# A change to a kernel

A Trainium2 kernel in Tile. Each change is traced through the code before it is run; then its result is given, and at the end why.

## The inputs

From the reference program:

~~~python
D_MODEL = 1024
BATCH = 1
SEQ = 2048
DEPTH = 1
D_MIX = D_MODEL
ATT_HEADS = 8
HEAD_DIM = 64
D_ATT = ATT_HEADS * HEAD_DIM
D_CONV = D_MIX - D_ATT
DILATED_PATTERNS = ((128, 1), (512, 4), (2048, 16))
ROPE_THETA = 500000.0
ROT_DIM = HEAD_DIM // 4
CONV_WIDTH = 31
N_MEM = 256
XATT_HEADS = 4
XATT_HEAD_DIM = D_MODEL // XATT_HEADS
D_FF = 4 * D_MODEL
D_IN = 3 * D_ATT + 2 * D_CONV
EPS = 1e-6
NEG_INF = -1e30
kernel_name = "hybrid_dilated_swa_conformer_encoder"
_drawn_inputs = setup_inputs
def setup_inputs(seed: int = 0) -> dict:
    key = jax.random.key(seed)
    ks = jax.random.split(key, 20)
    f32 = jnp.float32
    def w(k, shape, fan_in):
        return jax.random.normal(k, shape, f32) * (fan_in ** -0.5)
    def gain(k, shape):
        return 1.0 + 0.02 * jax.random.normal(k, shape, f32)
    return {
        "x": jax.random.normal(ks[0], (BATCH, SEQ, D_MODEL), f32),
        "mem": jax.random.normal(ks[1], (BATCH, N_MEM, D_MODEL), f32),
        "norm_mix_g": gain(ks[2], (DEPTH, D_MODEL)),
        "w_in": w(ks[3], (DEPTH, D_MODEL, D_IN), D_MODEL),
        "conv_w": w(ks[4], (DEPTH, CONV_WIDTH, D_CONV), CONV_WIDTH),
        "conv_b": 0.02 * jax.random.normal(ks[5], (DEPTH, D_CONV), f32),
        "conv_ln_g": gain(ks[6], (DEPTH, D_CONV)),
        "conv_ln_b": 0.02 * jax.random.normal(ks[7], (DEPTH, D_CONV), f32),
        "w_out": w(ks[8], (DEPTH, D_MIX, D_MODEL), D_MIX),
        "norm_x_g": gain(ks[9], (DEPTH, D_MODEL)),
        "norm_mem_g": gain(ks[10], (DEPTH, D_MODEL)),
        "w_xq": w(ks[11], (DEPTH, D_MODEL, D_MODEL), D_MODEL),
        "w_xk": w(ks[12], (DEPTH, D_MODEL, D_MODEL), D_MODEL),
        "w_xv": w(ks[13], (DEPTH, D_MODEL, D_MODEL), D_MODEL),
        "w_xo": w(ks[14], (DEPTH, D_MODEL, D_MODEL), D_MODEL),
        "norm_mlp_g": gain(ks[15], (DEPTH, D_MODEL)),
        "w_up": w(ks[16], (DEPTH, D_MODEL, D_FF), D_MODEL),
        "w_down": w(ks[17], (DEPTH, D_FF, D_MODEL), D_FF),
        "norm_final_g": gain(ks[18], (D_MODEL,)),
    }
def setup_inputs(seed=0):
    import zlib
    import numpy as np
    out = dict(_drawn_inputs(seed))
    spreads = {}
    factors = {'norm_mix_g': 5.658,
     'conv_b': 3.518,
     'conv_ln_g': 5.356,
     'conv_ln_b': 6.51,
     'norm_x_g': 8.0,
     'norm_mem_g': 8.0,
     'norm_mlp_g': 9.89,
     'norm_final_g': 8.463}
    for name, (base, spread) in spreads.items():
        noise = np.random.default_rng([zlib.crc32(name.encode()), seed]).standard_normal(out[name].shape)
        drawn = base * np.exp(spread * noise) if base else spread * noise
        out[name] = __import__('jax').numpy.asarray(drawn.astype(out[name].dtype))
    for name, factor in factors.items():
        out[name] = (out[name] * factor).astype(out[name].dtype)
    return out
~~~

## The kernel

This version passes the check below. Parts that the changes do not touch are left out, as marked.

~~~python
import math
from contextlib import ExitStack
from itertools import chain, islice
import numpy as np
import concourse.bass as bass
from concourse import mybir
from concourse.masks import make_identity
F32 = mybir.dt.float32
F32R = mybir.dt.float32r
F16 = mybir.dt.float16
BF16 = mybir.dt.bfloat16
I32 = mybir.dt.int32
AF = mybir.ActivationFunctionType
ALU = mybir.AluOpType
AX = mybir.AxisListType
PSUM = bass.MemoryType.PSUM
DRAM = bass.MemoryType.DRAM
P = 128
S = 2048
D = 1024
H = 8
HD = 64
DATT = 512
DCONV = 512
CW = 31
NMEM = 256
XH = 4
DFF = 4096
EPS = 1e-6
BIG = 1e30
KC = D // P
NG = S // 512
PADI = 16
ROW = 66
VW = 130
VR = 8 * VW
GV = {"mix": 0, "x": 8, "mlp": 16, "final": 24, "conv_b": 32, "ln_g": 36, "ln_b": 40}
def f(ap):
    return ap.bitcast(F32)
def hybrid_layer(ctx, tc, A, out):
    nc = tc.nc
    ACT, DVE, POOL, PE = nc.scalar, nc.vector, nc.gpsimd, nc.tensor
    def pool(name, space=None, stack=ctx, side="left"):
        kw = {"reuse_waits": "tile", "side": side} if space is None else {"space": space}
        return stack.enter_context(tc.tile_pool(name=name, bufs=1, **kw))
    def dma(o, i, q=None):
        (q or nc.sync).dma_start(o, i)
    dr = pool("dram", DRAM)
    top = pool("top", side="right")
    top.tile([P, 296], F32, name="tpad")
# ... lines 51 to 54 left out
    def ps(kind, name, shape=(P, 512), dtype=F32):
        if isinstance(banks[kind], str):
            kind = banks[kind]
        n = turn.get(kind, 0)
        turn[kind] = n + 1
        return psp.tile(list(shape), dtype, tag=f"bank{banks[kind][n % len(banks[kind])]}", name=name)
    last = {}
    def after(stack, *names):
        for nm in names:
            if nm in last:
                stack.enter_context(tc.issue_after(last[nm].ins))
    def pinned(gen, *names):
        while True:
            with ExitStack() as st:
                after(st, *names)
                if next(gen, st) is st:
                    return
            yield
    def weave(main, *sides):
        due = [0.0] * len(sides)
        for _ in main:
            for i, (side, rate) in enumerate(sides):
                due[i] += rate
                while due[i] >= 1:
                    due[i] -= 1
                    next(side, None)
    def drain(*gens):
        for g in gens:
            for _ in g:
                pass
    kscr = dr.tile([2, HD, H, 16, 160], F32R, name="kscr")
    qscr = dr.tile([2, HD, H, S], F32R, name="qscr")
    qfar = dr.tile([2, HD, H, 16, P], F32R, name="qfar")
    vtok = dr.tile([256 + S + 256, VR], F16, name="vtok")
    uscr = [dr.tile([P, 2080], F32, name=f"uscr{c}") for c in range(4)]
    xscr = [dr.tile([P, S], F32, name=f"xscr{k}") for k in range(KC)]
    cscr = [dr.tile([P, S], F32, name=f"cscr{c}") for c in range(4)]
    oscr = [[dr.tile([S, 2 * ROW], F32, name=f"oscr{p}_{q}") for q in (1, 2)] for p in range(4)]
    cath = [dr.tile([P, S], F32R, name=f"cath{k}") for k in range(KC)]
    catl = [dr.tile([P, S], F32R, name=f"catl{k}") for k in range(KC)]
    ascr = dr.tile([XH, P, KC, NMEM], F32, name="ascr")
    bscr = dr.tile([KC, P, KC, P], F32, name="bscr")
    ident = cst.tile([P, P], F32, name="ident")
    make_identity(nc, ident)
    ones = cst.tile([P, 4], F32, name="ones")
    DVE.memset(ones, 1.0)
    zero = cst.tile([P, 64], F32, name="zero")
    DVE.memset(zero, 0.0)
    mhalf = cst.tile([P, 1], F32, name="mhalf")
    DVE.memset(mhalf, -0.5)
    gv = cst.tile([P, 64], F32, name="gv")
    gm = cst.tile([P, 8], F32, name="gm")
    vinv = cst.tile([P, 4], F32, name="vinv")
    vmul = cst.tile([P, 4], F32, name="vmul")
    cw = cst.tile([P, 4, 32], F32, name="cw")
    rmem = cst.tile([P, 4], F32, name="rmem")
    cst.tile([P, 56], F32, name="cpad")
    lin = ExitStack()
    def setup0():
        mvec = t2("mvec", F32, (8, P))
        dma(mvec, A["norm_mem_g"][0].rearrange("(k p) -> k p", p=P))
        pm = ps("c", "pmvec")
        PE.transpose(pm[:, 0:8], mvec, ident[0:8, 0:8])
        ACT.copy(gm, pm[:, 0:8])
# ... lines 119 to 134 left out
    def gain(key, k):
        if key == "mem":
            return gm[:, k:k + 1]
        c = GV[key] + k
        return gv[:, c:c + 1]
    def rstd_col(dst, ss_ps, n, stat):
        v = stat.tile([P, 8], F32, tag="st_v", name="st_v", bufs=2)
        t = stat.tile([P, 8], F32, tag="st_t", name="st_t", bufs=2)
        DVE.tensor_scalar(v[:, :n], ss_ps, 1.0 / D, EPS, op0=ALU.mult, op1=ALU.add)
        newton_rsqrt(dst, v[:, :n], t[:, :n])
    def newton_rsqrt(dst, v, t):
        POOL.tensor_tensor(dst, v, mhalf.to_broadcast([P, v.shape[1]]), op=ALU.pow)
        DVE.tensor_tensor(t, dst, dst, op=ALU.mult)
        DVE.scalar_tensor_tensor(t, t, -0.5, v, op0=ALU.mult, op1=ALU.mult)
        DVE.scalar_tensor_tensor(dst, t, 1.5, dst, op0=ALU.add, op1=ALU.mult)
    def bcast_rows(dst_ps, col, n):
        for j in range(n):
            PE.transpose(dst_ps[:, j * P:(j + 1) * P], col[:, j:j + 1].to_broadcast([P, P]), ident)
    def wsplit2(wp, raw, name, bufs=2, shape=(P, 8, P), lo_eng=None):
        hi = wp.tile(list(shape), F32R, tag="whi", name=f"whi_{name}", bufs=bufs)
        lo = wp.tile(list(shape), F32R, tag="wlo", name=f"wlo_{name}", bufs=bufs)
        ACT.copy(hi, raw)
        (lo_eng or DVE).tensor_tensor(lo, raw, f(hi), op=ALU.subtract)
        return hi, lo
    def wcols(w, c0, n=P, rows=None):
        v = w.rearrange("(k p) m -> p k m", p=P)
        return v[:, :, c0:c0 + n] if rows is None else v[:, rows[0]:rows[1], c0:c0 + n]
    def mm3(o, lh, ll, rh, rl, first, end):
        PE.matmul(o, lh, rh, start=first, stop=False)
        PE.matmul(o, lh, rl, start=False, stop=False)
        last["pe"] = PE.matmul(o, ll, rh, start=False, stop=end)
    w_in, w_out = A["w_in"][0], A["w_out"][0]
    w_xq, w_xk, w_xv, w_xo = (A[n][0] for n in ("w_xq", "w_xk", "w_xv", "w_xo"))
    w_up, w_down = A["w_up"][0], A["w_down"][0]
    def conv_unit(c, n, alloc):
        u = alloc("u", (P, 542), f"cu{c}_{n}")
        dma(u, uscr[c][:, 512 * n:512 * n + 542])
        acc = alloc("acc", (P, 512), f"cacc{c}_{n}")
        DVE.tensor_scalar(acc, u[:, 0:512], cw[:, c, 0:1], gain("conv_b", c), op0=ALU.mult, op1=ALU.add)
        for t in range(1, CW):
            DVE.scalar_tensor_tensor(acc, u[:, t:t + 512], cw[:, c, t:t + 1], acc, op0=ALU.mult, op1=ALU.add)
            if t % 4 == 0:
                yield
        dma(cscr[c][:, 512 * n:512 * (n + 1)], acc)
        yield
    def conv_ln(n, alloc):
        sl = slice(512 * n, 512 * (n + 1))
        cs = []
        for c in range(4):
            t = alloc(f"cs{c}", F32, f"lc{n}_{c}")
            dma(t, cscr[c][:, sl])
            cs.append(t)
        sm = alloc("sum", F32, f"lsum{n}")
        q = alloc("q", F32, f"lq{n}")
        col = [alloc(f"col{i}", F32, f"lcol{n}{i}", (P, 4)) for i in range(3)]
        def colsum(key):
            pc = ps("c", f"lps{n}{key}")
            for j in range(4):
                last["pe"] = PE.matmul(pc[:, j:j + 1], sm[:, j * P:(j + 1) * P], ones[:, 0:1], start=True, stop=True)
            return pc[:, 0:4]
        DVE.tensor_tensor(sm, cs[0], cs[1], op=ALU.add)
        DVE.tensor_tensor(sm, sm, cs[2], op=ALU.add)
        DVE.tensor_tensor(sm, sm, cs[3], op=ALU.add)
        yield
        yield
        DVE.tensor_scalar(col[0], colsum("m"), -1.0 / DCONV, None, op0=ALU.mult)
        yield
        rb = ps("c", f"lrb{n}")
        bcast_rows(rb, col[0], 4)
        for c in range(4):
            DVE.tensor_tensor(cs[c], cs[c], rb, op=ALU.add)
        ACT.activation(sm, cs[0], AF.Square)
        for c in range(1, 4):
            ACT.activation(q, cs[c], AF.Square)
            DVE.tensor_tensor(sm, sm, q, op=ALU.add)
        yield
        yield
        yield
        DVE.tensor_scalar(col[1], colsum("v"), 1.0 / DCONV, EPS, op0=ALU.mult, op1=ALU.add)
        yield
        newton_rsqrt(col[0], col[1], col[2])
        yield
        rb2 = ps("c", f"lrc{n}")
        bcast_rows(rb2, col[0], 4)
        for c in range(4):
            DVE.tensor_tensor(cs[c], cs[c], rb2, op=ALU.mult)
        yield
        for c in range(4):
            ACT.activation(cs[c], cs[c], AF.Silu, bias=gain("ln_b", c), scale=gain("ln_g", c))
        for c in range(4):
            th_ = alloc("hi", F32R, f"lh{n}_{c}")
            tl_ = alloc("lo", F32R, f"ll{n}_{c}")
            ACT.copy(th_, cs[c])
            POOL.tensor_tensor(tl_, cs[c], f(th_), op=ALU.subtract)
            dma(f(cath[4 + c][:, sl]), f(th_))
            dma(f(catl[4 + c][:, sl]), f(tl_))
            yield
# ... lines 232 to 236 left out
    XH_ = {}
    XL_ = {}
    def xpool(part, i, n, name, shape=(P, 2, 512), dtype=F32R):
        return xna[n].tile(list(shape), dtype, tag=f"x{part}{i}", name=name)
    def xtiles(n):
        for i in range(KC // 2):
            for part, dst in (("h", XH_), ("l", XL_)):
                t = xpool(part, i, n, f"x{part}{i}_{n}")
                dst[2 * i, n], dst[2 * i + 1, n] = t[:, 0], t[:, 1]
    def load_nat(sp, src, name, bufs=10):
        t = [sp.tile([P, 512], F32, tag="nat", name=f"{name}_{e}", bufs=bufs) for e in range(2)]
        for e in range(2):
            dma(t[e], src[:, 512 * e:512 * e + 512])
        return t
    def nat_cols(t, k):
        return t[k // 4][:, (k % 4) * P:(k % 4 + 1) * P]
    def sumsq(sp, t, ss, j, n):
        for e in range(2):
            q = sp.tile([P, 512], BF16, tag="junk", name="junk", bufs=1)
            ACT.activation(q, t[e], AF.Square, accum_out=ss[:, n * e + j:n * e + j + 1])
    def rstd_nat(sp, nat, name):
        n = len(nat)
        ss = sp.tile([P, 8], F32, tag="ss", name=f"ss{name}", bufs=2)
        for j in range(n):
            sumsq(sp, nat[j], ss, j, n)
        r = sp.tile([P, 4], F32, tag="rs", name=f"rs{name}", bufs=2)
        DVE.tensor_tensor(ss[:, 0:n], ss[:, 0:n], ss[:, n:2 * n], op=ALU.add)
        rstd_col(r[:, 0:n], ss[:, 0:n], n, sp)
        return r
    def xprep(sp, n):
# ... lines 267 to 271 left out
        rbs = sp.tile([P, 512], F32, tag="rbs", name=f"rbs{n}", bufs=1)
        ACT.copy(rbs, rb)
        yield
        for k in range(KC):
# ... lines 276 to 278 left out
            xt = sp.tile([P, 512], F32, tag="xt", name=f"xts{n}_{k}", bufs=2)
            DVE.tensor_copy(xt, pt)
            dma(xscr[k][:, 512 * n:512 * (n + 1)], xt)
            xv = sp.tile([P, 512], F32, tag="xv", name=f"xv{n}_{k}", bufs=2)
# ... lines 283 to 286 left out
    def t2(name, dtype=F32, shape=(P, 512)):
        return lp.tile(list(shape), dtype, tag="t2", name=name, bufs=8)
    def memory(sp):
# ... lines 290 to 307 left out
        rbm = sp.tile([P, 2, NMEM], F32, tag="rbm", name="rbm")
# ... lines 309 to 312 left out
        def wtiles(name, shape=(P, 8, P)):
            i = cnt[0] % 4
            cnt[0] += 1
            if i < 2:
                return [wp.tile(list(shape), dt, tag=t, name=f"m{t}_{name}", bufs=2)
                        for t, dt in (("raw", F32), ("whi", F32R), ("wlo", F32R))]
            return [xpool(q, j, 2, f"m{q}{j}_{name}", shape, dt)
                    for q, j, dt in (("h", i - 2, F32), ("h", i, F32R), ("l", i, F32R))]
        def split(src, name, shape=(P, 8, P)):
            raw, hi, lo = wtiles(name, shape)
            dma(raw, src)
            ACT.copy(hi, raw)
            DVE.tensor_tensor(lo, raw, f(hi), op=ALU.subtract)
            return hi, lo
        def proj(w, name, th, tl):
            for j in range(KC):
                wh, wl = split(wcols(w, j * P), f"{name}{j}")
                pt = ps("mm", f"p{name}{j}")[:, 0:256]
                for k in range(KC):
                    mm3(pt, wh[:, k, :], wl[:, k, :], mh[k // 4][:, k % 4, :], ml[k // 4][:, k % 4, :],
                        k == 0, k == KC - 1)
                hv, lv = th[j // 4][:, j % 4, :], tl[j // 4][:, j % 4, :]
                ACT.copy(hv, pt)
                DVE.tensor_tensor(lv, pt, f(hv), op=ALU.subtract)
                yield
        def ttiles(name):
            return [[xpool(q, 2 + i, 3, f"t{q}{name}{i}", (P, 4, NMEM)) for i in range(2)] for q in "hl"]
# ... lines 340 to 390 left out
    def run(gens, steps):
        live = list(zip(gens, steps))
        while live:
            for g in list(live):
                for _ in range(g[1]):
                    if next(g[0], live) is live:
                        live.remove(g)
                        break
    def linear(wh, wl, n):
        pt = ps("mm", "lin")
        drain(linear_steps(pt, wh, wl, n))
        return pt
    def linear_steps(pt, wh, wl, n):
        for k in range(KC):
            mm3(pt, wh[:, k, :], wl[:, k, :], XH_[k, n], XL_[k, n], k == 0, k == KC - 1)
            if k < KC - 1:
                yield
    def pipeline(*units):
        next(units[0])
        next(units[0])
        if len(units) > 1:
            next(units[1])
        for i, u in enumerate(units):
            if i + 1 < len(units):
                next(units[i + 1])
            if i + 2 < len(units):
                next(units[i + 2])
            yield from u
    def glu(c, ns, fine=False):
        sig = {}
        def unit(x, c0):
            raw = wp.tile([P, 8, P], F32, tag="raw", name=f"raw_{x}{c}{ns[0]}", bufs=2)
            dma(raw, wcols(w_in, c0))
            yield
            wh, wl = wsplit2(wp, raw, f"{x}{c}{ns[0]}", lo_eng=POOL)
            yield
            for n in ns:
                pt = ps("mm", "lin")
                for _ in linear_steps(pt, wh, wl, n):
                    if fine:
                        yield
                if x == "g":
                    sig[n] = t2(f"sig{c}_{n}")
                    ACT.activation(sig[n], pt, AF.Sigmoid)
                else:
                    u = t2(f"u{c}_{n}")
                    last["dve"] = DVE.tensor_tensor(u, pt, sig[n], op=ALU.mult)
                    dma(uscr[c][:, 15 + 512 * n:15 + 512 * (n + 1)], u)
                yield
        return unit("g", 3 * DATT + DCONV + c * P), unit("a", 3 * DATT + c * P)
    def vscale():
        for pr in range(4):
# ... lines 443 to 452 left out
            with ExitStack() as st:
# ... lines 454 to 457 left out
                v = top.tile([P, 4], F32, tag="vs", name=f"vs{pr}", bufs=2)
# ... lines 459 to 465 left out
    def lin_v(g, ns):
        raws = []
        for e in range(2):
            raws.append(wp.tile([P, 8, P], F32, tag="raw", name=f"raw_v{g}{e}", bufs=2))
            dma(raws[e], wcols(w_in, 2 * DATT + 256 * g + P * e))
        yield
        wh = lbv.tile([P, 8, 256], F32R, tag="wvh", name=f"wvh{g}{ns[0]}")
        wl = lbv.tile([P, 8, 256], F32R, tag="wvl", name=f"wvl{g}{ns[0]}")
# ... lines 474 to 483 left out
        for t in range(4 * ns[0], 4 * ns[-1] + 4):
# ... lines 485 to 489 left out
            st = lbv.tile([P, 4, VW], F16, tag="vst", name=f"vst{g}_{t}", bufs=6)
# ... lines 491 to 499 left out
    def segs(c):
        o, p = [], 0
        while p < P:
            h, d = divmod(c * P + p, 48)
            m = min(48 - d, P - p)
            o.append((p, h, 16 + d, m))
            p += m
        return o
    def lin_qk(isq, c):
# ... lines 509 to 511 left out
        raw = wp.tile([P, 8, P], F32, tag="raw", name=f"raw_{nm}", bufs=2)
        if c == "r":
# ... lines 514 to 517 left out
            hi = wp.tile([P, 8, P], F32R, tag="whi", name=f"whi_{nm}", bufs=2)
            lo = wp.tile([P, 8, P], F32R, tag="wlo", name=f"wlo_{nm}", bufs=2)
# ... lines 520 to 530 left out
        yield
        def store(d, t, tail, q=None):
            if c != "r":
                for p, h, d0, m in segs(c):
                    dma(f(d[(slice(d0, d0 + m), h) + tail]), f(t[p:p + m]), q)
            else:
                v = d[(slice(0, 16), slice(0, H)) + tail]
                dma(f(v.rearrange("d h s -> (d h) s" if len(tail) == 1 else "d h r i -> (d h) r i")), f(t), q)
        w = 64 if isq else 80
        for n in range(NG):
            hf = n // 2
            i0 = 0 if isq or hf else PADI
            if n % 2 == 0:
                far = [lbk.tile([P, 16, 80], F32R, tag=f"st{x}", name=f"st{x}_{nm}{hf}", bufs=2)[:, :, 0:w] for x in "hl"]
# ... lines 545 to 577 left out
            if n % 2:
                for z, t in enumerate(far):
                    store((qfar if isq else kscr)[z], t, (slice(0, 16), slice(w * hf, w * hf + w)),
                          None if z or isq else nc.scalar)
            yield
    def ln_tiles(pl):
        def alloc(role, dtype, name, shape=(P, 512)):
            if role[:3] == "col":
                return pl.tile(list(shape), F32, tag="cl_" + role, name=name)
            if role[:2] == "cs":
                return pl.tile(list(shape), F32, tag="u" if role[2] < "2" else "acc", name=name, bufs=2)
            return pl.tile(list(shape), dtype, tag="vr", name=name, bufs=2)
        return alloc
    def conv_units(pl, n, cs=range(4)):
        for c in cs:
            yield from conv_unit(c, n, lambda role, shape, name: pl.tile(list(shape), F32, tag=role, name=name, bufs=2))
    def conv(pl, n):
        yield from pinned(conv_units(pl, n), "dve")
        yield from conv_ln(n, ln_tiles(pl))
    def both(*gens):
        for _ in zip(*gens):
            yield
        drain(*gens)
    def edges():
        zrow = wp.tile([16, 1, VR], F16, tag="raw", name="zrow", bufs=2)
        DVE.memset(zrow, 0.0)
        zb = zrow.to_broadcast([16, 16, VR])
        for t0 in (0, 256 + S):
            dma(vtok[t0:t0 + 256].rearrange("(q x) e -> q x e", q=16), zb)
        for c in range(4):
            dma(uscr[c][:, 0:15], zero[:, 0:15])
            dma(uscr[c][:, 15 + S:2080], zero[:, 0:17])
    with ExitStack() as st:
# ... lines 611 to 619 left out
        early01 = (0, 1)
        units = list(chain(glu(0, early01), glu(1, early01)))
        units += [lin_qk(isq, c) for c in ("r", 0, 1, 2) for isq in (False, True)]
        steps = pipeline(*units, *glu(2, early01), lin_v(0, alln), *glu(3, early01), lin_v(1, alln))
        next(steps)
        later = chain(xprep(sp, 2), xprep(sp, 3))
        weave(islice(steps, 7), (later, 2.5))
        drain(later)
    edges()
    vsc = vscale()
    with ExitStack() as st:
        lbk = pool("lin_k", stack=st)
        cu = pool("conv0", stack=st)
        conv0 = pinned(conv_units(cu, 0, (0, 1)), "dve")
        weave(islice(steps, 31), (vsc, 0.42), (conv0, 0.5))
        drain(vsc, conv0)
        next(steps)
    with ExitStack() as st:
        lbv = pool("lin_v", stack=st)
        cu = pool("conv0b", stack=st)
        conv0 = pinned(conv_units(cu, 0, (2, 3)), "dve")
        for _ in range(4):
            next(steps)
        weave(islice(steps, 8), (conv0, 1))
        for _ in range(4):
            next(steps)
        weave(steps, (conv0, 1.2))
        drain(conv0)
    early.close()
    kq = pool("att_keys", side="right")
    aq = pool("att_q", side="right")
    mask = pool("mask", side="right").tile([P, 6 * 256 + P], F32, name="mask")
    dma(mask, A["masks"])
    wk = pool("att_work", side="right")
    wk.tile([P, 144], F32, name="wpad")
    def att_probs(pat, m, so, dst, mn):
        nk = dst.shape[1]
        last["dve"] = DVE.tensor_tensor_reduce(dst, so, mask[:, 256 * m:256 * m + nk], 1.0, 3e38, ALU.add, ALU.min, mn)
        last["act"] = ACT.activation(dst, dst, AF.Exp, bias=mn, scale=-1.0)
    def att_turn(sm):
        pt = ps("T", "pt", (P, 4, P))
        for j in range(4):
            last["pe"] = PE.transpose(pt[:, j, :], sm[:, j, :], ident)
        ph = wk.tile([P, 4, P], F16, tag="ph", name="ph", bufs=3)
        pl = wk.tile([P, 4, P], F16, tag="pl", name="pl", bufs=3)
        ACT.copy(ph, pt)
        DVE.tensor_tensor(pl, pt, ph, op=ALU.subtract)
        return ph, pl
    def att_pv(o, th_, tl_, vv, first, end):
        PE.matmul(o, th_, vv[:, 0:HD + 1], start=first, stop=False)
        PE.matmul(o[:, 0:HD], th_, vv[:, HD + 2:VW], start=False, stop=False)
        last["pe"] = PE.matmul(o, tl_, vv[:, 0:HD + 1], start=False, stop=end)
    def low_parts(pl, n, bufs, tag):
        t = [pl.tile([P, n], F32R, tag=f"{tag}{i}", name=f"{tag}{i}") for i in range(bufs)]
        for x in t:
            POOL.memset(f(x[64:P]), 0.0)
        return t
    def load_keys(h, p):
        k = None
        if p:
            k = kq.tile([P, 16, 64], F32R, tag="k", name=f"k{p}{h}", bufs=2)
            dma(f(k), f(kscr[:, :, h].rearrange("x d r i -> (x d) r i")[:, :, 32 * p:32 * p + 64]))
        qh = kq.tile([P, 512], F32R, tag="qh", name=f"qh{p}{h}", bufs=2)
        ql = qlow[h % 2]
        cols = slice(512 * p, 512 * p + 512)
        for x in range(2):
            dma(f(qh[64 * x:64 * x + 64]), f(qscr[0, :, h, cols]))
        dma(f(ql[0:64]), f(qscr[1, :, h, cols]))
        return k, (qh, ql)
    def far_keys(p2_, h):
        k = p2_.tile([P, 16, 144], F32R, tag="k3", name=f"k3_{h}", bufs=2)
        dma(f(k), f(kscr[:, :, h].rearrange("x d r i -> (x d) r i")[:, :, 0:144]))
        return k
    def far_q(h, e):
        t = kq.tile([P, 1024], F32R, tag="k", name=f"qh3_{h}{e}", bufs=2)
        ql = qlow3[e]
        for x, d in ((0, t[0:64]), (0, t[64:P]), (1, ql[0:64])):
            dma(f(d), f(qfar[x, :, h, 8 * e:8 * e + 8, :].rearrange("d r i -> d (r i)")))
        return t, ql
    def att_far(p2_, h, k, vt, q):
        pr, hh = divmod(h, 2)
        o8 = {}
        def unit(rq, qh, ql):
            if rq % 2 == 0:
                o8[0] = p2_.tile([P, 8, ROW], F32, tag="o3", name=f"o3_{h}{rq}", bufs=2)
            o2 = o8[0]
            os_ = o2[:, 4 * (rq % 2):4 * (rq % 2) + 4]
            sm = wk.tile([P, 4, P], F32, tag="sm", name="sm", bufs=3)
            sg = []
            for g in range(2):
                sg.append(ps("S", "s3"))
                for e in range(2):
                    z = 2 * g + e
                    o = sg[g][:, 256 * e:256 * e + 256]
                    kv = k[:, 4 * rq + 2 * g:4 * rq + 2 * g + 2, PADI:PADI + P]
                    PE.matmul(o, qh[:, P * z:P * z + P], kv, start=True, stop=False)
                    last["pe"] = PE.matmul(o, ql[:, P * z:P * z + P], kv, start=False, stop=True)
            for z in range(4):
                o = sg[z // 2][:, 384 * (z % 2):384 * (z % 2) + P]
                att_probs(2, 6, o, sm[:, z], os_[:, z, HD + 1:HD + 2])
            yield
            ph, pl = att_turn(sm)
            yield
            opt = ps("O", "opt3", (P, 4, HD + 1))
            for z in range(4):
                att_pv(opt[:, z], ph[:, z], pl[:, z], vt[2][:, 4 * rq + z, hh * VW:(hh + 1) * VW], True, True)
            if rq % 2:
                ACT.copy(os_[:, :, 0:HD + 1], opt)
            else:
                DVE.tensor_copy(os_[:, :, 0:HD + 1], opt)
            if rq % 2:
                dma(oscr[pr][1].rearrange("(p r) (h e) -> p r h e", r=16, h=2)[:, 4 * rq - 4:4 * rq + 4, hh], o2,
                    nc.scalar)
        for rq in range(4):
            if rq == 0:
                q[1] = far_q(h, 1)
            yield unit(rq, *(x[:, 512 * (rq % 2):512 * (rq % 2) + 512] for x in q[rq // 2]))
            if rq == 2 and h < H - 1:
                q[0] = far_q(h + 1, 0)
    def combine(p, pr, o0):
        ld = aq.tile([P, 2, 4, 2, ROW], F32, tag="ld", name=f"ld{p}{pr}")
        for i in range(2):
            dma(ld[:, i].rearrange("p j h e -> p j (h e)"),
                oscr[pr][i][512 * p:512 * (p + 1)].rearrange("(j p) e -> p j e", p=P))
        yield
        yield
        if p == 0:
            for _ in range(2 if pr < 3 else 1):
                yield
        sm_ = top.tile([P, 5, 8], F32, tag="csm", name=f"csm{p}{pr}")
        e3 = top.tile([P, 3, 4, 2], F32, tag="ce", name=f"ce{p}{pr}")
        mm_ = sm_[:, 0].rearrange("p (j h) -> p j h", h=2)
        W = POOL
        with ExitStack() as st:
            after(st, "dve")
            DVE.tensor_tensor(mm_, ld[:, 0, :, :, HD + 1], ld[:, 1, :, :, HD + 1], op=ALU.min)
            DVE.tensor_tensor(mm_, mm_, o0[:, :, :, HD + 1], op=ALU.min)
        W.tensor_tensor(e3[:, 0], mm_, o0[:, :, :, HD + 1], op=ALU.subtract)
        for i in range(2):
            W.tensor_tensor(e3[:, 1 + i], mm_, ld[:, i, :, :, HD + 1], op=ALU.subtract)
        yield
        with ExitStack() as st:
            after(st, "act")
            ACT.activation(e3, e3, AF.Exp)
        d3 = sm_[:, 1:4].rearrange("p q (j h) -> p q j h", h=2)
        W.tensor_tensor(d3[:, 0], e3[:, 0], o0[:, :, :, HD], op=ALU.mult)
        for i in range(2):
            W.tensor_tensor(d3[:, 1 + i], e3[:, 1 + i], ld[:, i, :, :, HD], op=ALU.mult)
        dn = sm_[:, 4]
        W.tensor_tensor(dn, sm_[:, 1], sm_[:, 2], op=ALU.add)
        W.tensor_tensor(dn, dn, sm_[:, 3], op=ALU.add)
        yield
        with ExitStack() as st:
            after(st, "dve")
            DVE.reciprocal(dn, dn)
        d2 = dn.rearrange("p (j h) -> p j h", h=2)
        for i in range(3):
            W.tensor_tensor(e3[:, i], e3[:, i], d2, op=ALU.mult)
        at = aq.tile([P, 4, 2, HD], F32, tag="cat", name=f"cat{p}{pr}")
        for i in range(3):
            src = ld[:, i - 1, :, :, 0:HD] if i else o0[:, :, :, 0:HD]
            W.tensor_tensor(src if i else at, src, e3[:, i].unsqueeze(3).to_broadcast([P, 4, 2, HD]), op=ALU.mult)
            if i:
                W.tensor_tensor(at, at, src, op=ALU.add)
        yield
        yield
        ct = [aq.tile([P, 512], F32R, tag=f"ct{x}", name=f"ct{x}{p}{pr}") for x in "hl"]
        with ExitStack() as st:
            after(st, "pe", "act", "dve")
            pt = ps("T", f"catT{p}{pr}")
            for j in range(4):
                PE.transpose(pt[:, j * P:(j + 1) * P], at[:, j].rearrange("p h d -> p (h d)"), ident)
            vs = vinv[:, pr:pr + 1]
            ACT.activation(ct[0], pt, AF.Copy, scale=vs)
            DVE.scalar_tensor_tensor(ct[1], pt, vs, f(ct[0]), op0=ALU.mult, op1=ALU.subtract)
        for t, d in zip(ct, (cath, catl)):
            dma(f(d[pr][:, 512 * p:512 * (p + 1)]), f(t))
        yield
    def att_units(p, far, then):
        keys = q3 = None
        if far:
            keys, q3 = far_keys(far, 0), [far_q(0, 0), None]
        vt = {}
        def load_v(pr):
            es = slice(pr * 2 * VW, (pr + 1) * 2 * VW)
            if far:
                vt[2] = far.tile([P, 16, 2 * VW], F16, tag="v3", name=f"v3_{pr}")
                dma(vt[2], vtok[256:256 + S, es].rearrange("(i r) e -> i r e", r=16))
            vt[1] = aq.tile([P, 4, 2, 2 * VW], F16, tag="v2", name=f"v2_{p}{pr}")
            for c in range(2):
                src = vtok[512 * (p + c):512 * (p + c) + 512, es].rearrange("(i a b) e -> b a i e", a=4, b=4)
                for b in range(4):
                    dma(vt[1][:, b, c], src[b])
            vt[0] = aq.tile([P, 5, 2 * VW], F16, tag="v1", name=f"v1_{p}{pr}")
            for c in range(5):
                t0 = 256 + 512 * p + P * c - 64
                dma(vt[0][:, c], vtok[t0:t0 + P, es].rearrange("(i r) e -> r i e", r=16))
        def unit(pr, hh, pat, g, k, q_, os_, opt):
            sp_ = ps("S", "s")
            sm = wk.tile([P, 4, P], F32, tag="sm", name="sm", bufs=3)
            probs = []
            for z in range(2):
                blk = 2 * g + z
                if pat == 0:
                    qs = slice(P * blk, P * blk + P)
                    kv = k[:, :, 8 * blk + 12:8 * blk + 28].rearrange("p r (c i) -> p c r i", c=2)
                    m = 0 if 4 * p + blk == 0 else (2 if 4 * p + blk == 15 else 1)
                else:
                    qs = slice(blk, 512, 4)
                    kv = k[:, blk:16:4, 0:64].rearrange("p r (c i) -> p c r i", c=2)
                    m = 3 if p == 0 else (5 if p == NG - 1 else 4)
                o = sp_[:, 256 * z:256 * z + 256]
                for x in range(2):
                    last["pe"] = PE.matmul(o, q_[x][:, qs], kv, start=x == 0, stop=x == 1)
                probs.append((pat, m, o, sm[:, 2 * z:2 * z + 2].rearrange("p c q -> p (c q)"),
                              os_[:, blk, hh, HD + 1:HD + 2]))
            for a in probs:
                att_probs(*a)
            yield
            ph, pl = att_turn(sm)
            yield
            if g == 0:
                opt.append(ps("O", "opt", (P, 4, HD + 1)))
            for z in range(2):
                blk = 2 * g + z
                for c in range(2):
                    vv = vt[1][:, blk, c] if pat else vt[0][:, blk + c]
                    att_pv(opt[0][:, blk], ph[:, 2 * z + c], pl[:, 2 * z + c], vv[:, hh * VW:(hh + 1) * VW],
                           c == 0, c == 1)
            if g:
                if hh:
                    ACT.copy(os_[:, :, hh, 0:HD + 1], opt[0])
                else:
                    DVE.tensor_copy(os_[:, :, hh, 0:HD + 1], opt[0])
            if g and hh and pat:
                dma(oscr[pr][0][512 * p:512 * (p + 1)].rearrange("(p b) e -> p b e", b=4),
                    os_.rearrange("p b h e -> p b (h e)"), nc.scalar)
            if g and hh and not pat:
                then(pr, os_)
                if pr < H // 2 - 1:
                    load_v(pr + 1)
        for pr in range(H // 2):
            if pr == 0:
                load_v(0)
            K = [load_keys(2 * pr + hh, p) for hh in range(2)]
            o0 = aq.tile([P, 4, 2, ROW], F32, tag="o0", name=f"o0_{p}{pr}", bufs=2)
            o1 = None
            for hh in range(2):
                k, q_ = K[hh]
                if far:
                    h, k = 2 * pr + hh, keys
                    if h < H - 1:
                        keys = far_keys(far, h + 1)
                    yield from att_far(far, h, k, vt, q3)
                if hh == 0:
                    o1 = (far if far and pr % 2 else aq).tile([P, 4, 2, ROW], F32, tag="o1", name=f"o1_{p}{pr}")
                for pat in (1, 0):
                    opt = []
                    for g in range(2):
                        yield unit(pr, hh, pat, g, k, q_, o1 if pat else o0, opt)
    def att(p, far=None):
        comb = iter(())
        def then(pr, o0):
            nonlocal comb
            drain(comb)
            comb = combine(p, pr, o0)
            next(comb)
        a = b = None
        for u in chain(att_units(p, far, then), (None, None)):
            if u:
                next(u)
            yield
            if a:
                next(a)
            if b:
                next(b, None)
            next(comb, None)
            yield
            a, b = u, a
        for _ in comb:
            yield
    turn_w = [0]
    def wpost(src, name, shape=(P, 8, P)):
        raw = wp.tile(list(shape), F32, tag="raw", name=f"raw_{name}", bufs=2)
        dma(raw, src)
        n = turn_w[0]
        turn_w[0] += 1
        return wsplit2(wq if n % 4 > 1 else wp, raw, name, shape=shape)
    wout = {}
    def ahead(m):
        raw = wp.tile([P, 8, P], F32, tag="raw", name=f"raw_o0{m}", bufs=2)
        dma(raw, wcols(w_out, m * P))
        yield
        wout[m] = wsplit2(wp, raw, f"o0{m}")
        turn_w[0] += 1
        yield
    banks.update(mm=(0, 1), S=(3, 4), T=(5, 6), O=(7, 2), c="T")
    qlow = low_parts(kq, 512, 2, "ql")
    with ExitStack() as st:
        p2_ = pool("att_far", stack=st, side="right")
        p2_.tile([P, 16, 144], F32R, tag="k3", name="k3", bufs=2)
        qlow3 = low_parts(p2_, 1024, 2, "ql3")
        p2_.tile([P, 176], F32, name="farpad")
        rest = pinned(pipeline(*(u for c in range(4) for u in glu(c, (2, 3), True)), ahead(0), ahead(1)), "pe")
# ... lines 924 to 926 left out
        def ln_alloc(role, dtype, name, shape=(P, 512)):
            if role[:3] == "col":
                return top.tile(list(shape), F32, tag="cl_" + role, name=name)
            if role in ("cs0", "cs1"):
                if not c01:
                    c01.append(aq.tile([P, 2, 512], F32, tag="ld", name="lc01"))
                return c01[0][:, int(role[2])]
            if role in ("cs2", "cs3", "sum"):
                return aq.tile(list(shape), F32, tag={"cs2": "cth", "cs3": "ctl", "sum": "cat"}[role], name=name)
            return t2(name, dtype)
        ln0 = pinned(conv_ln(0, ln_alloc), "pe")
        first = pinned(att(0, p2_), "pe")
        weave(islice(first, 50), (ln0, 0.33), (rest, 0.8))
        drain(ln0)
        weave(islice(first, 74), (rest, 0.8))
        drain(rest)
    lin.close()
    banks.update(mm=(0, 1, 2), O=(7,))
    wq = pool("w_post", side="right")
    xp_ = pool("post_x")
    zp = pool("post_z")
    yp = pool("post_y")
    pp = pool("post")
    cv = pool("conv")
    def tmp(name, bufs=4, dtype=F32, shape=(P, 512)):
        return pp.tile(list(shape), dtype, tag="tmp", name=name, bufs=bufs)
    def xpair(q, j, name):
        return xp_.tile([P, 2, 512], F32R, tag=f"x{q}{j}", name=name)
    def ytile(q, k, name, dtype=F32R):
        return yp.tile([P, 512], dtype, tag=f"y{q}{k}", name=name)
    def add_sq(hsl, ssum, first):
        if first:
            ACT.activation(ssum, hsl, AF.Square)
        else:
            q = tmp("sq")[:, 0:hsl.shape[1]]
            ACT.activation(q, hsl, AF.Square)
            DVE.tensor_tensor(ssum, ssum, q, op=ALU.add)
    def ssum_tile(name):
        return pp.tile([P, 512], F32, tag="ssum", name=f"ssum{name}", bufs=2)
    def rstd_from(ssum):
        pc = ps("c", "nps")
        n = ssum.shape[1] // P
        for j in range(n):
            PE.matmul(pc[:, j:j + 1], ssum[:, j * P:(j + 1) * P], ones[:, 0:1], start=True, stop=True)
        r = top.tile([P, 8], F32, tag="nr", name="nr", bufs=2)
        rstd_col(r[:, 0:n], pc[:, 0:n], n, top)
        return r
    cats = {}
    def load_cat(p, half):
        d = cats.setdefault(p, {})
        for j in range(2):
            for q, src in (("h", cath), ("l", catl)):
                t = xpair(q, 2 * half + j, f"cat{q}{p}{half}{j}")
                for e in range(2):
                    d[q, 4 * (1 - half) + 2 * j + e] = t[:, e]
        for j in range(2):
            if j == 0 or half == 0 or p:
                load_pair(p, half, j)
    def load_pair(p, half, j):
        for q, src in (("h", cath), ("l", catl)):
            for e in range(2):
                k = 4 * (1 - half) + 2 * j + e
                dma(f(cats[p][q, k]), f(src[k][:, 512 * p:512 * (p + 1)]))
# ... lines 990 to 1011 left out
    def post(p):
# ... lines 1013 to 1016 left out
        hs = [zp.tile([P, 512], F32, tag=f"z{m}", name=f"h{p}_{m}") for m in range(KC)]
        def ytiles(name):
            return {(q, k): ytile(q, k, f"{name}{q}{p}_{k}") for k in range(KC) for q in "hl"}
        def from_x(m):
            x = tmp("res")
            dma(x, xscr[m][:, ts])
            return x
# ... lines 1024 to 1031 left out
        for h in range(XH):
# ... lines 1033 to 1038 left out
            for t2_ in range(2):
                sp_ = ps("S", "xs")
                mx = top.tile([P, 2], F32, tag="xmx", name="xmx", bufs=3)
                dn = top.tile([P, 2], F32, tag="xdn", name="xdn", bufs=3)
# ... lines 1043 to 1075 left out
        FG = 8
        end = p == NG - 1
# ... lines 1078 to 1098 left out
            def down(mp2, t, w, wh, wl):
                sl = slice(t, t + w)
                for e in range(2):
                    m = 2 * mp2 + e
                    es = slice(P * e, P * e + P)
                    pt = ps("mm", "dn")[:, 0:w]
                    for k in range(4):
                        mm3(pt, wh[:, k, es], wl[:, k, es], hh["h", k][:, sl], hh["l", k][:, sl], k == 0, k == 3)
                    last["dve"] = DVE.tensor_tensor(hs[m][:, sl], hs[m][:, sl], pt, op=ALU.add)
                    if fg == FG - 1:
                        add_sq(hs[m][:, sl], fsum[:, sl], m == 0)
# ... lines 1110 to 1117 left out
        def final(t, w):
# ... lines 1119 to 1124 left out
            for j in range(w // P):
# ... lines 1126 to 1136 left out
                yield
        if end:
            for t in range(0, 512, 256):
                for mp2 in range(4):
                    down(mp2, t, 256, *wd[mp2])
                yield from final(t, 256)
        else:
            load_cat(p + 1, 1)
            yield from final(0, 512)
    for p in range(NG):
        main = post(p)
        if p == 0:
            weave(islice(pinned(main, "pe"), 6), (first, 2.4))
            drain(first)
        sides = [(att(p + 1), 0.95), (conv(cv, p + 1), 0.55)] if p + 1 < NG else []
        weave(main, *sides)
        drain(*(g for g, _ in sides))
def _constants():
    q = np.arange(P)[:, None]
    big = np.float32(BIG)
    def m01(valid):
        return np.where(valid, np.float32(0), big).astype(np.float32)
    c, r, i = np.meshgrid(np.arange(2), np.arange(16), np.arange(8), indexing="ij")
    t1 = (128 * c - 64 + 16 * i + r).reshape(-1)[None, :]
    c, a, i = np.meshgrid(np.arange(2), np.arange(4), np.arange(32), indexing="ij")
    t2 = (4 * (32 * c - 16 + i) + a).reshape(-1)[None, :]
    out = []
    for t in (t1, t2):
        band = np.abs(t - q) <= 64
        out += [m01(band & (t >= 0)), m01(band), m01(band & (t < P))]
    out.append(m01(np.abs(np.arange(P)[None, :] - q) <= 64))
    masks = np.concatenate(out, axis=1)
    freqs = np.float32(500000.0) ** (-np.arange(0, 16, 2, dtype=np.float32) / np.float32(16))
    ang = np.arange(S, dtype=np.float32)[:, None] * freqs.astype(np.float32)[None, :]
    cos, sin = np.cos(ang).T, np.sin(ang).T
    j = np.arange(P) % 64 // 8
    sg = np.where(np.arange(P) < 64, -1.0, 1.0).astype(np.float32)[:, None]
    rope = np.stack([cos[j], sg * sin[j]]).astype(np.float32)
    return {"masks": np.ascontiguousarray(masks), "rope": np.ascontiguousarray(rope)}
_INS = ['x', 'mem', 'norm_mix_g', 'w_in', 'conv_w', 'conv_b', 'conv_ln_g', 'conv_ln_b', 'w_out', 'norm_x_g',
        'norm_mem_g', 'w_xq', 'w_xk', 'w_xv', 'w_xo', 'norm_mlp_g', 'w_up', 'w_down', 'norm_final_g']
_OUTS = [((1, 2048, 1024), 'float32')]
def kernel(**inputs):
# ... lines 1180 to 1186 left out
    src = {n: inputs[n] for n in _INS}
    src.update(_constants())
    for name, a in src.items():
        a = _np.ascontiguousarray(a)
        arrays[f"in_{name}_dram"] = a
        args[name] = nc.dram_tensor(f"in_{name}_dram", a.shape, _mybir.dt.from_np(a.dtype), kind="ExternalInput").ap()
    outs = []
    for i, (shape, dtype) in enumerate(_OUTS):
        dt = _mybir.dt.from_np(_np.dtype(dtype))
        outs.append(nc.dram_tensor(f"out_{i}_dram", shape, dt, kind="ExternalOutput").ap())
# ... lines 1197 to 1202 left out
~~~

## The check

Each version is built for the chip and then run in the instruction-level simulator with its race detector on. The run must end, and the outputs must be finite and agree with the reference within bounds. A version can fail by a data race, a semaphore race, a deadlock, NaN or inf, wrong values, a read of memory that it has not written, or a refusal by the build. The simulator fills memory that was never written with NaN and refuses most reads of bytes that still belong to an earlier tile. Tile gives a tile its slot at its first write; tiles of one tag take their slots in the order in which the code first writes them, while other ready work may be reordered; a deadlock over slots is found when the kernel is built. The race detector takes semaphore waits and drains, with what follows from them, as order. Queue order serves between TensorE's matmuls and transposes, except in the row-tile case below; on another engine it does not order a compute instruction's write after an earlier compute instruction's read, whatever the distance. It also counts as data races, when nothing orders them, two engines on one PSUM bank and 32-partition quadrant, reads included; two matmuls from different row tiles of one tiling mode into one bank and quadrant; and two Pool instructions in which different Q7 cores both read or both write the same 16 partitions, the cores being counted from each operand's start partition. A wait on an engine's compute instruction covers its earlier compute instructions. Most reads of SBUF or PSUM bytes last written under another tensor's name are refused, padding included.

## Change 1, to the kernel above

~~~diff
--- before.py
+++ after.py
@@ -166,9 +166,11 @@
     w_in, w_out = A["w_in"][0], A["w_out"][0]
     w_xq, w_xk, w_xv, w_xo = (A[n][0] for n in ("w_xq", "w_xk", "w_xv", "w_xo"))
     w_up, w_down = A["w_up"][0], A["w_down"][0]
-    def conv_unit(c, n, alloc):
+    def conv_load(c, n, alloc):
         u = alloc("u", (P, 542), f"cu{c}_{n}")
         dma(u, uscr[c][:, 512 * n:512 * n + 542])
+        return u
+    def conv_unit(c, n, alloc, u):
         acc = alloc("acc", (P, 512), f"cacc{c}_{n}")
         DVE.tensor_scalar(acc, u[:, 0:512], cw[:, c, 0:1], gain("conv_b", c), op0=ALU.mult, op1=ALU.add)
         for t in range(1, CW):
@@ -588,9 +590,16 @@
                 return pl.tile(list(shape), F32, tag="u" if role[2] < "2" else "acc", name=name, bufs=2)
             return pl.tile(list(shape), dtype, tag="vr", name=name, bufs=2)
         return alloc
-    def conv_units(pl, n, cs=range(4)):
-        for c in cs:
-            yield from conv_unit(c, n, lambda role, shape, name: pl.tile(list(shape), F32, tag=role, name=name, bufs=2))
+    def conv_units(pl, n, cs=(0, 1, 2, 3), ahead=True):
+        def alloc(role, shape, name):
+            return pl.tile(list(shape), F32, tag=role, name=name, bufs=2)
+        u = conv_load(cs[0], n, alloc)
+        yield
+        yield
+        for i, c in enumerate(cs):
+            nxt = conv_load(cs[i + 1], n, alloc) if ahead and i + 1 < len(cs) else None
+            yield from conv_unit(c, n, alloc, u)
+            u = nxt or (conv_load(cs[i + 1], n, alloc) if i + 1 < len(cs) else None)
     def conv(pl, n):
         yield from pinned(conv_units(pl, n), "dve")
         yield from conv_ln(n, ln_tiles(pl))
@@ -630,14 +639,14 @@
     with ExitStack() as st:
         lbk = pool("lin_k", stack=st)
         cu = pool("conv0", stack=st)
-        conv0 = pinned(conv_units(cu, 0, (0, 1)), "dve")
+        conv0 = pinned(conv_units(cu, 0, (0, 1), False), "dve")
         weave(islice(steps, 31), (vsc, 0.42), (conv0, 0.5))
         drain(vsc, conv0)
         next(steps)
     with ExitStack() as st:
         lbv = pool("lin_v", stack=st)
         cu = pool("conv0b", stack=st)
-        conv0 = pinned(conv_units(cu, 0, (2, 3)), "dve")
+        conv0 = pinned(conv_units(cu, 0, (2, 3), False), "dve")
         for _ in range(4):
             next(steps)
         weave(islice(steps, 8), (conv0, 1))
@@ -685,7 +694,13 @@
         for x in range(2):
             dma(f(qh[64 * x:64 * x + 64]), f(qscr[0, :, h, cols]))
         dma(f(ql[0:64]), f(qscr[1, :, h, cols]))
-        return k, (qh, ql)
+        if p == 0:
+            return k, (qh, ql), None
+        qp = kp.tile([P, 512], F32R, tag="qhp", name=f"qhp{p}{h}", bufs=2)
+        lp_ = qlowp[h % 2]
+        for d, t in ((qp, qh), (lp_[0:64], ql[0:64])):
+            POOL.tensor_copy(d.rearrange("p (b i) -> p b i", b=4), t.rearrange("p (i b) -> p b i", b=4))
+        return k, (qh, ql), (qp, lp_)
     def far_keys(p2_, h):
         k = p2_.tile([P, 16, 144], F32R, tag="k3", name=f"k3_{h}", bufs=2)
         dma(f(k), f(kscr[:, :, h].rearrange("x d r i -> (x d) r i")[:, :, 0:144]))
@@ -814,7 +829,7 @@
             for c in range(5):
                 t0 = 256 + 512 * p + P * c - 64
                 dma(vt[0][:, c], vtok[t0:t0 + P, es].rearrange("(i r) e -> r i e", r=16))
-        def unit(pr, hh, pat, g, k, q_, os_, opt):
+        def unit(pr, hh, pat, g, k, q_, qp, os_, opt):
             sp_ = ps("S", "s")
             sm = wk.tile([P, 4, P], F32, tag="sm", name="sm", bufs=3)
             probs = []
@@ -825,12 +840,13 @@
                     kv = k[:, :, 8 * blk + 12:8 * blk + 28].rearrange("p r (c i) -> p c r i", c=2)
                     m = 0 if 4 * p + blk == 0 else (2 if 4 * p + blk == 15 else 1)
                 else:
-                    qs = slice(blk, 512, 4)
+                    qs = slice(P * blk, P * blk + P) if qp else slice(blk, 512, 4)
                     kv = k[:, blk:16:4, 0:64].rearrange("p r (c i) -> p c r i", c=2)
                     m = 3 if p == 0 else (5 if p == NG - 1 else 4)
                 o = sp_[:, 256 * z:256 * z + 256]
                 for x in range(2):
-                    last["pe"] = PE.matmul(o, q_[x][:, qs], kv, start=x == 0, stop=x == 1)
+                    q = qp if pat and qp else q_
+                    last["pe"] = PE.matmul(o, q[x][:, qs], kv, start=x == 0, stop=x == 1)
                 probs.append((pat, m, o, sm[:, 2 * z:2 * z + 2].rearrange("p c q -> p (c q)"),
                               os_[:, blk, hh, HD + 1:HD + 2]))
             for a in probs:
@@ -858,25 +874,39 @@
                 then(pr, os_)
                 if pr < H // 2 - 1:
                     load_v(pr + 1)
+        load_v(0)
+        nxt = load_keys(0, p)
         for pr in range(H // 2):
-            if pr == 0:
-                load_v(0)
-            K = [load_keys(2 * pr + hh, p) for hh in range(2)]
             o0 = aq.tile([P, 4, 2, ROW], F32, tag="o0", name=f"o0_{p}{pr}", bufs=2)
             o1 = None
+            tail = []
             for hh in range(2):
-                k, q_ = K[hh]
+                h = 2 * pr + hh
+                k, *q_ = nxt
                 if far:
-                    h, k = 2 * pr + hh, keys
+                    k = keys
                     if h < H - 1:
                         keys = far_keys(far, h + 1)
                     yield from att_far(far, h, k, vt, q3)
                 if hh == 0:
                     o1 = (far if far and pr % 2 else aq).tile([P, 4, 2, ROW], F32, tag="o1", name=f"o1_{p}{pr}")
+                us = {}
                 for pat in (1, 0):
                     opt = []
-                    for g in range(2):
-                        yield unit(pr, hh, pat, g, k, q_, o1 if pat else o0, opt)
+                    us[pat] = [unit(pr, hh, pat, g, k, *q_, o1 if pat else o0, opt) for g in range(2)]
+                if far and pr == H // 2 - 1:
+                    tail.append(us)
+                    if hh:
+                        for pat in (1, 0):
+                            for u in tail:
+                                yield from u[pat]
+                    else:
+                        nxt = load_keys(h + 1, p)
+                    continue
+                yield us[1][0]
+                if h < H - 1:
+                    nxt = load_keys(h + 1, p)
+                yield from (us[1][1], *us[0])
     def att(p, far=None):
         comb = iter(())
         def then(pr, o0):
@@ -938,11 +968,13 @@
         first = pinned(att(0, p2_), "pe")
         weave(islice(first, 50), (ln0, 0.33), (rest, 0.8))
         drain(ln0)
-        weave(islice(first, 74), (rest, 0.8))
+        weave(islice(first, 66), (rest, 0.86))
         drain(rest)
     lin.close()
     banks.update(mm=(0, 1, 2), O=(7,))
     wq = pool("w_post", side="right")
+    kp = pool("att_turned", side="right")
+    qlowp = low_parts(kp, 512, 2, "qlp")
     xp_ = pool("post_x")
     zp = pool("post_z")
     yp = pool("post_y")
@@ -1146,7 +1178,7 @@
     for p in range(NG):
         main = post(p)
         if p == 0:
-            weave(islice(pinned(main, "pe"), 6), (first, 2.4))
+            weave(islice(pinned(main, "pe"), 6), (first, 3.4))
             drain(first)
         sides = [(att(p + 1), 0.95), (conv(cv, p + 1), 0.55)] if p + 1 < NG else []
         weave(main, *sides)
~~~

### Trace

1. The hunks in diff order.
 - `conv_load` is split from `conv_unit`. It touches `uscr` and tag `u`.
 - `conv_units` loads ahead on tag `u`, bufs 2, with two opening yields. The calls for n=0 pass `False`.
 - `load_keys` for p>0 adds `qhp` [P,512] F32R bufs 2, writes `qlowp[h % 2]`, and makes two Pool copies.
 - `unit` takes `qp`. Pattern 1 reads a contiguous slice of it.
 - `att_units` loads keys one head ahead and reorders the last far pair through `tail`.
 - 74 becomes 66 and rate 0.8 becomes 0.86.
 - There is a new pool `kp` and new tiles `qlowp`.
 - 2.4 becomes 3.4.

2. Convolution, n=0. Does a load run before its `uscr` write is traced? The four units of glu(0) and glu(1) give 2 yields each. `next(steps)` plus 7 is 8, so c=0 and c=1 are written before `conv0` starts. In the second block c=2 loads at the first next. c=3 loads at the 11th next instead of the 9th (2 opening yields, then 8 of the unit), so it moves later, never earlier.

3. Convolution, ahead=True. u(c0) and u(c1) fill both slots. At i=1, `conv_load(cs[2])` needs c0's slot, and c0's 31 reads are already traced. At i=3, `nxt` is None and the fallback is guarded by `i + 1 < len(cs)`. `uscr` is complete because `drain(rest)` precedes `post`. `conv_ln` takes the `u` and `acc` slots only after the units end. `u = nxt or (...)` tests a tile's truth; the printed lines do not define that, and an ordinary object is true.

4. Is the turned query the same data? The copy gives qp[128b+i] = qh[4i+b]. The old slice `slice(blk, 512, 4)` read 4i+blk. For b=0 the columns are 0, 4, ..., 508; for b=2, 2, 6, ..., 510; for b=3, 3, 7, ..., 511. They are equal. Pattern 0 keeps `q_`. For p=0 `qp` is None and the old slice is used.

5. Who writes the new bytes? `qhp` is written on all 128 partitions. `lp_` has 0:64 from the copy and 64:128 from the memset in `low_parts`. Both copies are SBUF to SBUF on Pool, which is legal, with one input each. Between the two, each Q7 core keeps to its own 16 partitions. The upper-half memset touches partitions the copy into `lp_` never writes. Rewriting `qlowp[h%2]` for h+2 follows h's pattern-1 matmuls in the trace, and Tile generates that wait.

6. Key lookahead. `yield us[1][0]` returns after `next(u)` has issued that unit's score matmuls. Then `load_keys(h+1)` takes slot (h+1)%2 of `k`, `qh` and `ql`, whose readers belong to head h-1 and have all been issued. For h=0, 3 and 6 this holds; at h=7 no load follows.

7. Tail, p=0, pr=3. At hh=0 the units of head 6 are created but not run; `load_keys(7)` takes the slot of head 5. `k3_6` and `k3_7` fill the two slots, and no ninth far key is asked for. The order is 6 and 7 on pattern 1, then 6 and 7 on pattern 0. `opt` lists stay per head and pattern with g=0,1 adjacent. `then(3, o0)` fires in the last unit.

8. How far is `first` when `att_far` closes? Each entry gives two yields. Before: 50+74=124, entry 62, where the last far unit (60) finishes its third phase. After: 50+66=116, entry 58, where the last far unit (56) finishes. In both, near units still read `k3_7` after the close, up to the 127th next. Before, that needed 3 nexts, met within two main steps at 2.4. Now it needs 11, met only after main step 4 (13 nexts at 3.4). `wq` takes over the k3 region, and main is pinned on PE. If main's third step multiplied with `wq` weights, a cycle could form. `post` and `resid_linear` are left out, so this stays open as a risk.

9. Does `kp` fit? It is opened beside `wq`, and nothing printed is freed for it. It holds `qhp` 2×2048 and `qlp0`, `qlp1` 2×2048, so 8192 bytes per partition. The post phase in bytes, from printed tiles:
 - `kq`: k 8192, qh 4096, ql 4096 = 16384.
 - `aq`: ld 4224, v2 4160, v1 2624, o0 4224, o1 2112, cat 2048, cth and ctl 4096 = 23488.
 - mask 6656; `wk` 6144+3072+3072+576 = 12864.
 - `wp`: raw, whi and wlo at 2×4096 each = 24576; `wq` 16384.
 - `xp_` 8×4096 = 32768; `zp` 8×2048 = 16384; `yp` 16×2048 = 32768.
 - `pp`: tmp 8192, ssum 4096 = 12288.
 - `cv`: u 4352, acc 4096, vr 4096, columns 96 = 12640.
 - `cst` 1952; `top` about 1984 (tpad 1184 and small columns).
 The sum is about 211136 before the change.

10. The limit. The Trainium skill's SBUF page gives 224 KiB active less 16 KiB of descriptor scratch, about 208 KiB, or 212992 bytes. The old version leaves 1856 bytes. The new one needs about 219328, which is 6336 too many.

11. Is the limit really that one here? The far phase checks it: `top` 1984, `kq` 16384, `aq` 23488, mask 6656, `wk` 12864, `att_far` 18432+8192+8320+4224+2112+704 = 41984, `cst` 1952, `wp` 24576, t2 16384, and x tiles for n=2,3 65536. That is 211808, again just under 212992. Two phases packed to within 2 KiB of the same figure speak for it. The left-out part of `kernel` could set a smaller scratch, which is not visible.

12. Could `kp` use freed ground? `lin` and `att_far` are already closed in the post sum of step 9, so their space is counted as free. `wp`, `aq`, `kq` and `wk` are all still used by `wpost` and `att(p + 1)`. Nothing printed shrinks.

13. Weighing. Indices, slots and values of the turned queries close. The pool sum overruns by about 6 KiB, and it is met at the build ahead of any schedule question. The longer use of `k3` after the close is the second risk, as a slot cycle. The forecast is a refusal for lack of SBUF space.

Verdict before the run: the build refuses it (chance of passing: 33 in 100).

### Result

The version was refused by the build.

~~~text
ValueError: Not enough space for pool "conv" with 12.34375 kb per partition, max_allocated=0 in MemoryType.SB. There was 6 kb per partition left
  Pool allocated at kernel.py:45
  line 1229, in kernel: with _tile.TileContext(nc, schedule_with_timeline_sim=True) as tc, ExitStack() as ctx:
~~~

## Trying a fix

Steps 9 and 10 found it. The pool "conv" needs 12.34375 kb and 6 kb are left, so 6496 bytes are missing; `kp` takes 8192. Halving `kp` returns 4096, and one slot fewer for `sm` and `ph` returns 3072: 7168 in all.

~~~diff
--- before.py
+++ after.py
@@ -670,5 +670,5 @@
         for j in range(4):
             last["pe"] = PE.transpose(pt[:, j, :], sm[:, j, :], ident)
-        ph = wk.tile([P, 4, P], F16, tag="ph", name="ph", bufs=3)
+        ph = wk.tile([P, 4, P], F16, tag="ph", name="ph", bufs=2)
         pl = wk.tile([P, 4, P], F16, tag="pl", name="pl", bufs=3)
         ACT.copy(ph, pt)
@@ -697,6 +697,6 @@
         if p == 0:
             return k, (qh, ql), None
-        qp = kp.tile([P, 512], F32R, tag="qhp", name=f"qhp{p}{h}", bufs=2)
-        lp_ = qlowp[h % 2]
+        qp = kp.tile([P, 512], F32R, tag="qhp", name=f"qhp{p}{h}", bufs=1)
+        lp_ = qlowp[0]
         for d, t in ((qp, qh), (lp_[0:64], ql[0:64])):
             POOL.tensor_copy(d.rearrange("p (b i) -> p b i", b=4), t.rearrange("p (i b) -> p b i", b=4))
@@ -720,5 +720,5 @@
             o2 = o8[0]
             os_ = o2[:, 4 * (rq % 2):4 * (rq % 2) + 4]
-            sm = wk.tile([P, 4, P], F32, tag="sm", name="sm", bufs=3)
+            sm = wk.tile([P, 4, P], F32, tag="sm", name="sm", bufs=2)
             sg = []
             for g in range(2):
@@ -832,5 +832,5 @@
         def unit(pr, hh, pat, g, k, q_, qp, os_, opt):
             sp_ = ps("S", "s")
-            sm = wk.tile([P, 4, P], F32, tag="sm", name="sm", bufs=3)
+            sm = wk.tile([P, 4, P], F32, tag="sm", name="sm", bufs=2)
             probs = []
             for z in range(2):
@@ -904,8 +904,8 @@
                         nxt = load_keys(h + 1, p)
                     continue
-                yield us[1][0]
+                yield from us[1]
                 if h < H - 1:
                     nxt = load_keys(h + 1, p)
-                yield from (us[1][1], *us[0])
+                yield from us[0]
     def att(p, far=None):
         comb = iter(())
@@ -975,5 +975,5 @@
     wq = pool("w_post", side="right")
     kp = pool("att_turned", side="right")
-    qlowp = low_parts(kp, 512, 2, "qlp")
+    qlowp = low_parts(kp, 512, 1, "qlp")
     xp_ = pool("post_x")
     zp = pool("post_z")
@@ -1179,5 +1179,5 @@
         main = post(p)
         if p == 0:
-            weave(islice(pinned(main, "pe"), 6), (first, 3.4))
+            weave(islice(pinned(main, "pe"), 6), (first, 6))
             drain(first)
         sides = [(att(p + 1), 0.95), (conv(cv, p + 1), 0.55)] if p + 1 < NG else []
~~~

13 KiB then face 12.34375, leaving 672 bytes. One turned pair suffices because the next load follows both pattern-1 score units; at most two `sm` and two `ph` are live in the trace. The rate 6 gives 12 nexts before main's third step, against the 11 that step 8 needs for the last `k3_7` read. Left-out lines of `post` and the shifted pool overlaps remain the risk of a slot deadlock. Chance of passing: 72 in 100.

The patched version produced NaN or inf.

~~~text
NonfiniteError: catl7_110 has 65536 nan elements, 100%
~~~

### A second try, on top of the first

The space fault is gone: the kernel built and ran, and a fault hidden behind the refusal shows. The message says all 65536 elements of `catl7`, a [128, 512] block, are NaN: a DRAM block read before it is written. `conv_ln` writes it in its last `c`. In `conv(cv, p + 1)` each of four units yields 8 times and `conv_ln` 13 times, so that store was traced at next 45; the change's two opening yields make it 47. At 0.55 per main step this moves from step 82 to 86. A left-out line of `post` likely calls `load_cat(p + 1, 0)` in between. The yields that hide the first load should stay, so the side's rate must rise: 0.58 reaches 47 at step 82 again.

~~~diff
--- before.py
+++ after.py
@@ -1181,5 +1181,5 @@
             weave(islice(pinned(main, "pe"), 6), (first, 6))
             drain(first)
-        sides = [(att(p + 1), 0.95), (conv(cv, p + 1), 0.55)] if p + 1 < NG else []
+        sides = [(att(p + 1), 0.95), (conv(cv, p + 1), 0.58)] if p + 1 < NG else []
         weave(main, *sides)
         drain(*(g for g, _ in sides))
~~~

At 0.58 the 47th next comes after main step 82, where the 45th came in the passing kernel, so the store of `catl7` precedes the load in the trace and Tile orders them. Block 0 comes from `ln0`, which is drained. Yield counts of `att` for p>0 are unchanged. Convolution steps move slightly against `post`, with little risk of a slot cycle; a further read that was hidden remains possible. Chance of passing: 84 in 100.

The patched version passed the check.

The run confirms that with both patches the kernel fits, ends and agrees with the reference; it was not run on a chip. The patches cure both faults. Given up are the second turned buffer, the load one unit earlier, and one slot each of `sm` and `ph`. The rate 6 for `first` was not tested alone. The second try guessed at `post`, whose load from `catl7` is not printed. Its steps are those of the `weave`: for `p` = 0, six steps of `post` come before it. Only yield counts and the rate keep the store before the load, so draining `conv` before the load would be firmer.

## Why change 1 failed

All pools open at one time must fit in the space that the Trainium skill's SBUF page gives, about 208 KiB after the scratch. Before the change 1696 bytes were spare. The second rule is Tile's: it orders a read after a write only if the write is traced first. The convolution side had run far enough ahead of the read by its yield count and its rate alone.

On a chip. The build refuses this version, so no program exists and nothing reaches a chip.

The trace in hindsight. The forecast was right about the refusal: steps 9 and 10 decided it. Step 10 is slightly off: "6336 too many" is 6496 by the message, and "leaves 1856 bytes" is 1696. The terms of step 9 do add up to 211136, so the 160 bytes lie in left-out lines or in the limit, which the message does not print. Steps 2 and 3 followed the loads from `uscr` but not what the two opening yields did to the later stores to `cath` and `catl`; that second fault showed once the kernel was built. The slot cycle of step 8 stays untested, since the patched version also raised the rate of `first`.

To carry over. When a change opens a new pool beside others that stay open, add up every pool live in that phase in bytes, padding included, and compare the spare room with the new tiles. The refusal may name a later, unchanged pool. When it changes the yields or the rate of a woven generator, recount when each of its stores is traced against the first load of the same bytes.
